# A change to a kernel

A Trainium2 kernel in raw Bass. Each change is traced through the code before it is run; then its result is given, and at the end why.

## The inputs

From the reference program:

~~~python
D_MODEL = 1024
BATCH = 1
SEQ = 1024
DEPTH = 1
D_MIX = D_MODEL
D_POOL = D_MIX // 2
D_CONV = D_MIX - D_POOL
POOL_WINDOWS = (2, 4, 8, 16)
N_POOL_GROUPS = len(POOL_WINDOWS)
POOL_GROUP = D_POOL // N_POOL_GROUPS
CONV_WIDTH = 31
N_CONV_HEADS = 4
CONV_HEAD = D_CONV // N_CONV_HEADS
D_IN = D_POOL + 2 * D_CONV
N_GROUPS = 4
EXPERTS_PER_GROUP = 8
N_EXPERTS = N_GROUPS * EXPERTS_PER_GROUP
TOP_K_FINE = 2
D_EXPERT = D_MODEL // 2
MOE_BLOCK = 128
D_PLE = 256
LN_EPS = 1e-5
DN_ALPHA = (2 * DEPTH) ** 0.25
DN_BETA = (8 * DEPTH) ** -0.25
kernel_name = "hybrid_pool_conv_hmoe_deepnorm"
_drawn_inputs = setup_inputs
def setup_inputs(seed: int = 0) -> dict:
    key = jax.random.key(seed)
    k = jax.random.split(key, 26)
    f32 = jnp.float32
    nrm = lambda kk, shape, s: jax.random.normal(kk, shape, f32) * s
    L = DEPTH
    return {
        "x": nrm(k[0], (BATCH, SEQ, D_MODEL), 1.0),
        "p": nrm(k[1], (DEPTH, BATCH, SEQ, D_PLE), 1.0),
        "w_in": nrm(k[2], (L, D_MODEL, D_IN), D_MODEL ** -0.5),
        "w_pool_mix": nrm(k[3], (L, N_POOL_GROUPS, POOL_GROUP, POOL_GROUP), POOL_GROUP ** -0.5),
        "pool_scale": 1.0 + nrm(k[4], (L, D_POOL), 0.1),
        "w_dw": nrm(k[5], (L, CONV_WIDTH, D_CONV), CONV_WIDTH ** -0.5),
        "b_dw": nrm(k[6], (L, D_CONV), 0.01),
        "conv_ln_g": 1.0 + nrm(k[7], (L, D_CONV), 0.05),
        "conv_ln_b": nrm(k[8], (L, D_CONV), 0.01),
        "w_out": nrm(k[9], (L, D_MIX, D_MODEL), D_MIX ** -0.5 * DN_BETA),
        "ln1_g": 1.0 + nrm(k[10], (L, D_MODEL), 0.05),
        "ln1_b": nrm(k[11], (L, D_MODEL), 0.01),
        "w_coarse": nrm(k[12], (L, D_MODEL, N_GROUPS), D_MODEL ** -0.5),
        "b_coarse": nrm(k[13], (L, N_GROUPS), 0.01),
        "w_fine": nrm(k[14], (L, D_MODEL, N_EXPERTS), D_MODEL ** -0.5),
        "b_fine": nrm(k[15], (L, N_EXPERTS), 0.01),
        "w_gate": nrm(k[16], (L, N_EXPERTS, D_MODEL, D_EXPERT), D_MODEL ** -0.5),
        "w_up": nrm(k[17], (L, N_EXPERTS, D_MODEL, D_EXPERT), D_MODEL ** -0.5),
        "w_down": nrm(k[18], (L, N_EXPERTS, D_EXPERT, D_MODEL), D_EXPERT ** -0.5 * DN_BETA),
        "ln2_g": 1.0 + nrm(k[19], (L, D_MODEL), 0.05),
        "ln2_b": nrm(k[20], (L, D_MODEL), 0.01),
        "w_ple_proj": nrm(k[21], (L, D_PLE, D_MODEL), D_PLE ** -0.5 * DN_BETA),
        "w_ple_gate": nrm(k[22], (L, D_MODEL, D_MODEL), D_MODEL ** -0.5),
        "ln3_g": 1.0 + nrm(k[23], (L, D_MODEL), 0.05),
        "ln3_b": nrm(k[24], (L, D_MODEL), 0.01),
    }
def setup_inputs(seed=0):
    import zlib
    import numpy as np
    out = dict(_drawn_inputs(seed))
    spreads = {}
    factors = {'b_dw': 8.0,
     'conv_ln_g': 3.51,
     'conv_ln_b': 23.682,
     'ln1_b': 4.179,
     'b_coarse': 25.034,
     'b_fine': 25.139,
     'ln2_b': 6.087,
     'ln3_b': 5.698}
    for name, (base, spread) in spreads.items():
        noise = np.random.default_rng([zlib.crc32(name.encode()), seed]).standard_normal(out[name].shape)
        drawn = base * np.exp(spread * noise) if base else spread * noise
        out[name] = __import__('jax').numpy.asarray(drawn.astype(out[name].dtype))
    for name, factor in factors.items():
        out[name] = (out[name] * factor).astype(out[name].dtype)
    return out
~~~

## The kernel

This version passes the check below. Parts that the changes do not touch are left out, as marked.

~~~python
import concourse.bass as bass
from concourse import mybir
from contextlib import ExitStack
P = 128
def build_block(nc, x, p, w_in, w_pool_mix, pool_scale, w_dw, b_dw, conv_ln_g, conv_ln_b, w_out,
                ln1_g, ln1_b, w_coarse, b_coarse, w_fine, b_fine, w_gate, w_up, w_down,
                ln2_g, ln2_b, w_ple_proj, w_ple_gate, ln3_g, ln3_b, out, *debug):
    f32, f32r, i32 = mybir.dt.float32, mybir.dt.float32r, mybir.dt.int32
    ALU, ACT, AX = mybir.AluOpType, mybir.ActivationFunctionType, mybir.AxisListType
    ADD, SUB, MUL = ALU.add, ALU.subtract, ALU.mult
    _, S, D = x.shape
    TT = S // P
    KC = D // P
    HALF = S // 2
    DEPTH = p.shape[0]
    DP = p.shape[3]
    KP = DP // P
    NPG = w_pool_mix.shape[1]
    DPOOL = NPG * P
    DCONV = w_dw.shape[2]
    HEADS = DCONV // P
    TAPS = w_dw.shape[1]
    WINDOWS = [2 << g for g in range(NPG)]
    NG = w_coarse.shape[2]
    NE = w_fine.shape[2]
    EG = NE // NG
    NR = NG + NE
    FE = w_gate.shape[3]
    KF = FE // P
    KH = KC // 2
    BT = 64
    MAXB = 64
    IN_FLIGHT = 3
    SLOTS = 3
    ROUND = NG * SLOTS
    NG_TURN = ROUND // NG
    ALPHA = float((2 * DEPTH) ** 0.25)
    EPS = 1e-5
    BIG = 8192.0
    NPRM = TAPS + 4
    PAD = TAPS - 1
    WPAD = 16
    ctx = ExitStack()
    with ctx:
        RING = 16512
        GU = KC * 2 * FE * 4
        WD = KF * D * 4
        SLOT = GU + WD
        FIX = RING + SLOTS * SLOT
        def at(name, shape, dt, offset):
            return nc.alloc_sbuf_tensor_at(name, shape, dt, offset=offset)
# ... lines 52 to 54 left out
        def fix(name, shape, dt=f32):
            size = 4
            for n in shape[1:]:
                size *= n
            a = at(name, shape, dt, top[0])
            top[0] += (size + 31) // 32 * 32
            return a
        xh = fix("xh", [P, TT, D])
# ... lines 63 to 65 left out
        before = fix("before", [P, P])
        prm = fix("prm", [P, HEADS, NPRM])
        wr = fix("wr", [P, KC, NR])
        rbias = fix("rbias", [P, NR])
        io64 = fix("io64", [P, MAXB])
        iolo = fix("iolo", [P, P])
        tokA = fix("tokA", [P, 2, TT])
        tokB = fix("tokB", [P, 2, TT])
        halfv = fix("halfv", [P, 1])
        thr = fix("thr", [P, S // BT])
        rev4 = fix("rev4", [P, NG])
        rev8 = fix("rev8", [P, EG])
        rcnt = fix("rcnt", [P, WPAD])
        epsv = fix("epsv", [P, 1])
# ... lines 80 to 86 stand in the diff
        sidx = fix("sidx", [P, 1], i32)
        SCR = top[0]
        SCR_END = 229368
        xTh = at("xTh", [P, KC, S], f32r, RING)
        xTl = at("xTl", [P, KC, S], f32r, RING + SLOT)
        mixT = at("mixT", [P, KC, S], f32, RING + 2 * SLOT)
        P0, P1, P2 = (RING + s * SLOT + GU for s in range(SLOTS))
        wch = [at(f"wch{j}", [P, KC, P], f32r, P0 + j * 4096) for j in range(3)]
        wcl = [at(f"wcl{j}", [P, KC, P], f32r, (P0 + 3 * 4096, P1, P1 + 4096)[j]) for j in range(3)]
        win2 = at("win2", [P, S], f32, P1 + 8192)
        win3 = at("win3", [P, S], f32, P1 + 12288)
        wcs = [at(f"wcs{j}", [P, KC, P], f32, P2 + j * 4096) for j in range(3)]
        yv = at("yv", [P, S], f32, FIX + 4 * 4096)
# ... lines 100 to 104 left out
        def scratch(name, shape, dt=f32):
            size = 4
            for n in shape[1:]:
                size *= n
            a = at(name, shape, dt, scr[0])
            scr[0] += (size + 31) // 32 * 32
            if scr[0] > SCR_END:
                raise ValueError(name)
            return a
# ... lines 114 to 130 left out
        hTt = scratch("hTt", [P, KC, P])
# ... lines 132 to 169 left out
        tpre = tiny("tpre", [P, TT + 1, NE])
        nbf = tiny("nbf", [P, NE])
        incl = tiny("incl", [P, NE])
        cmp16 = tiny("cmp16", [P, NE, S // BT])
# ... lines 174 to 194 stand in the diff
        pTh = [scratch(f"pTh{b}", [P, KP, P], f32r) for b in range(2)]
        pTl = [scratch(f"pTl{b}", [P, KP, P], f32r) for b in range(2)]
        turn3 = scratch("turn3", [P, 1])
        st2 = scratch("st2", [P, 2, 6])
        mv2 = scratch("mv2", [P, 2])
        st3 = scratch("st3", [P, 2, 6])
        mv3 = scratch("mv3", [P, 2])
        sd3 = scratch("sd3", [P, 2])
        ps = ctx.enter_context(nc.psum_tensor("ps", [P, 8, 512], f32))
        def bank(b, n=1):
            return ps[:, b, :] if n == 1 else ps[:, b:b + n, :].rearrange("q b n -> q (b n)")
        h_dram = nc.dram_tensor("h_dram", [2 * S, D // 2], f32, kind="Internal").ap()
        y_dram = nc.dram_tensor("y_dram", [4 * S, D // 2], f32, kind="Internal").ap()
        def sem(name):
            return ctx.enter_context(nc.semaphore(name))
# ... lines 210 to 259 left out
        lg_ready = sem("lg_ready")
# ... lines 261 to 276 left out
        part_in = [[sem(f"part_in{s}_{m}") for m in range(6)] for s in range(SLOTS)]
        gath = sem("gath")
        gidx_ready = sem("gidx_ready")
        sidx_ready = sem("sidx_ready")
        hbt_done = sem("hbt_done")
        hbt_ready = sem("hbt_ready")
        gu_done = sem("gu_done")
        silu_ready = sem("silu_ready")
        gact_ready = sem("gact_ready")
        at_done = sem("at_done")
        at_ready = sem("at_ready")
# ... lines 288 to 294 stand in the diff
        yp_in = [sem(f"yp_in{b}") for b in range(2)]
        pt_in = [sem(f"pt_in{b}") for b in range(2)]
        v2_ready = sem("v2_ready")
# ... lines 298 to 303 stand in the diff
        gate_done = sem("gate_done")
        ple_done = sem("ple_done")
        n3_ready = sem("n3_ready")
        m3_ready = sem("m3_ready")
        sig3_ready = sem("sig3_ready")
        z3_ready = sem("z3_ready")
# ... lines 310 to 314 left out
        def passes(dst, ah, al, bh, bl, first, last):
            nc.tensor.matmul(dst, ah, bh, start=first, stop=False)
# ... lines 317 to 330 left out
        def bc_row(v):
            return v.rearrange("a n -> (a n)").rearrange("(o n) -> o n", o=1).broadcast_to([P, v.shape[1]])
        @block.sync
        def _(sp):
            w_in_v = w_in[0].rearrange("(k q) n -> q k n", q=P)
            def chunk(j, i):
                sp.dma_start(wcs[j][:, :, :], w_in_v[:, :, bass.ds(chunk_col(j, i), P)]).then_inc(wc_in[j], 16)
            x_v = x[0].rearrange("(t q) d -> q t d", q=P)
            def load_x(c, done):
                sp.dma_start(xh[:, 2 * c:2 * c + 2, :], x_v[:, 2 * c:2 * c + 2, :]).then_inc(done, 16)
# ... lines 341 to 351 left out
            sp.wait_ge(wcl_ready[2], HEADS)
# ... lines 353 to 357 left out
            sp.dma_start(g1[:, :], bc_row(ln1_g)).then_inc(ln1_in, 16)
            sp.dma_start(b1[:, :], bc_row(ln1_b)).then_inc(ln1_in, 16)
            sp.dma_start(xh[:, 0:TT // 2, :], x_v[:, 0:TT // 2, :]).then_inc(x_again[0], 16)
# ... lines 361 to 363 left out
            def piece(v, s, m, turn=0):
                e, g = NG_TURN * turn + v // NG, v % NG
                if m < 4:
                    src = (wg_v, wu_v)[m % 2]
                    ks = slice(m // 2 * KH, (m // 2 + 1) * KH)
                    dst = gu_w[s][:, ks, m % 2, :]
                else:
                    src = wd_v
                    ks = slice((m - 4) * KF // 2, (m - 3) * KF // 2)
                    dst = wd_w[s][:, ks, :]
# ... lines 374 to 378 left out
            sp.wait_ge(conv_out, HEADS)
            sp.dma_start(xh[:, TT // 2:TT, :], x_v[:, TT // 2:TT, :]).then_inc(x_again[1], 16)
            h_rows = h_dram.rearrange("(t q c) n -> t q (c n)", q=P, c=2)
            def store_h(t, b, _):
                sp.wait_ge(h_ready, t + 1)
                sp.dma_start(h_rows[bass.ds(t, 1), :, :].rearrange("a q n -> (a q) n"), hb[b][:, :]).then_inc(h_stored[b], 16)
# ... lines 385 to 389 left out
            first = [(v, m) for v in range(SLOTS) for m in range(4)] + [(SLOTS - 1, 4), (SLOTS - 1, 5)]
# ... lines 391 to 397 left out
            def next_expert(v, turn):
                s, r = v % SLOTS, ROUND // SLOTS * turn + v // SLOTS
                sp_end = sp.value_load(bnd[0:1, bass.ds(ROUND * turn + v - (SLOTS - 1), 1)], min_val=1, max_val=MAXB)
                for m in range(6):
                    if m == 0:
                        sp.wait_ge(gu_done, sp_end)
                    if m == 4:
                        sp.wait_ge(down_done, sp_end)
# ... lines 406 to 409 left out
                    else:
                        sp.wait_ge(part_in[SLOTS - 1][m + 6 - IN_FLIGHT], 16 * r)
                    piece(v, s, m, turn)
            with sp.Fori(0, (NE - SLOTS) // ROUND) as turn:
                for v in range(SLOTS, SLOTS + ROUND):
# ... lines 415 to 429 stand in the diff
            out_rows = out.rearrange("a (t q) n -> (a t) q n", q=P)
            def load_tile(t, b):
# ... lines 432 to 439 stand in the diff
                    sp.wait_ge(yt_done, t + 1)
                    load_tile(t + 2, b)
                sp.wait_ge(o_ready, t + 1)
                sp.dma_start(out_rows[bass.ds(t, 1), :, :].rearrange("a q n -> (a q) n"), ob[b][:, :]).then_inc(o_stored[b], 16)
# ... lines 444 to 447 left out
        def _(pool):
            n_own = [0]
            def own(ins):
                n_own[0] += 1
                ins.then_inc(pool_own, 1)
                pool.wait_ge(pool_own, n_own[0])
# ... lines 454 to 460 left out
            pool.dma_start(wr[:, :, 0:NG], w_coarse[0].rearrange("(k q) n -> q k n", q=P)).then_inc(small_in, 16)
            pool.dma_start(wr[:, :, NG:NR], w_fine[0].rearrange("(k q) n -> q k n", q=P)).then_inc(small_in, 16)
            pool.dma_start(rbias[:, 0:NG], bc_row(b_coarse)).then_inc(small_in, 16)
            pool.dma_start(rbias[:, NG:NR], bc_row(b_fine)).then_inc(small_in, 16)
# ... lines 465 to 491 left out
            def windows(g):
                pool.wait_ge(up_ready, 2 * (g + 1))
                src, pad = upT, WPAD
# ... lines 495 to 500 left out
                while w < WINDOWS[g]:
                    dst = dsts[n % 2]
# ... lines 503 to 514 left out
                nc.gpsimd.tensor_tensor(pooled[:, :], cur_sum[:, 0:S], upT[:, WPAD:WPAD + S], SUB).then_inc(pooled_ready, 1)
# ... lines 516 to 523 left out
            for k in range(KC):
                pool.wait_ge(woh_ready, k + 1)
                nc.gpsimd.tensor_tensor(wol[:, k, :], wos[k % 2][:, :], woh[:, k, :].bitcast(f32), SUB).then_inc(wol_ready, 1)
# ... lines 527 to 533 left out
            def gather(n):
                nc.gpsimd.tensor_copy(gidx[:, :], gtab[:, bass.ds(n, 1)]).then_inc(gidx_ready, 1)
                pool.wait_ge(gidx_ready, n + 1)
                pool.reg_alu(bound, nil, 2 * S - 1, ADD)
                nc.gpsimd.indirect_dma_start(
                    out=hblk[:, :], out_offset=None, in_=h_dram,
                    in_offset=bass.IndirectOffsetOnAxis(ap=gidx[:, 0:1], axis=0),
                    bounds_check=bound, oob_is_err=False).then_inc(gath, 16)
            def scatter(n, first=False):
                if not first:
                    pool.wait_ge(scat, n * 16)
                nc.gpsimd.tensor_copy(sidx[:, :], stab[:, bass.ds(n, 1)]).then_inc(sidx_ready, 1)
                pool.wait_ge(sidx_ready, n + 1)
                pool.wait_ge(y_ready, n + 1)
                pool.reg_alu(bound, nil, 4 * S - 1, ADD)
                nc.gpsimd.indirect_dma_start(
                    out=y_dram, out_offset=bass.IndirectOffsetOnAxis(ap=sidx[:, 0:1], axis=0),
                    in_=yb[:, :], in_offset=None,
                    bounds_check=bound, oob_is_err=False).then_inc(scat, 16)
            pool.wait_ge(h_stored[0], 16 * TT // 2)
            pool.wait_ge(h_stored[1], 16 * TT // 2)
            gather(0)
# ... lines 556 to 565 stand in the diff
            def scale_shift(t, b, _):
                pool.wait_ge(n3_ready, t + 1)
                nc.gpsimd.tensor_tensor(ob[b][:, :], ob[b][:, :], g3[:, :], MUL).then_inc(m3_ready, 1)
                pool.wait_ge(m3_ready, t + 1)
                nc.gpsimd.tensor_tensor(ob[b][:, :], ob[b][:, :], b3[:, :], ADD).then_inc(o_ready, 1)
            pairs(pool, scale_shift)
        @block.scalar
        def _(act):
            CP = ACT.Copy
            def high(j, i):
                act.wait_ge(wc_in[j], 16 * (i + 1))
                nc.scalar.activation(wch[j][:, :, :], wcs[j][:, :, :], CP).then_inc(wch_ready[j], 1)
            for t in range(TT):
                act.wait_ge(xt_done, t + 1)
                nc.scalar.activation(xTh[:, :, t * P:(t + 1) * P],
                                     bank(4 + 2 * (t % 2), 2).rearrange("q (k m) -> q k m", k=KC), CP).then_inc(xh_ready, 1)
# ... lines 582 to 591 left out
            def pool_input(i, th):
# ... lines 593 to 595 left out
                nc.scalar.activation(upT[:, WPAD + th * HALF:WPAD + (th + 1) * HALF], bank(4 + th), CP).then_inc(up_ready, 1)
            def pool_output(i):
                for th in range(2):
                    act.wait_ge(mix_done, 2 * i + th + 1)
                    nc.scalar.activation(mixT[:, i, th * HALF:(th + 1) * HALF],
                                         bank(6 + th), CP, scale=prm[:, i, NPRM - 1:NPRM]).then_inc(mix_ready, 1)
            def head_square(i):
                act.wait_ge(dev_ready, i + 1)
                nc.scalar.activation(sqr[:, :, :].rearrange("q t m -> q (t m)"), yv[:, :], ACT.Square).then_inc(sq_ready, 1)
            def head_deviation(i):
                act.wait_ge(var_done, i + 1)
                nc.scalar.activation(csd[:, :], bank(6)[:, 0:TT], ACT.Sqrt, bias=epsv[:, :]).then_inc(csd_ready, 1)
            def head_swish(i):
                act.wait_ge(yn_ready, i + 1)
                nc.scalar.activation(mixT[:, i + NPG, :], yv[:, :], ACT.Silu,
                                     scale=cur[i % 2][:, TAPS + 1:TAPS + 2], bias=cur[i % 2][:, TAPS + 2:TAPS + 3]).then_inc(conv_out, 1)
# ... lines 612 to 618 left out
            for i in range(1, HEADS):
                gate_sigmoid(i)
                if i < HEADS - 1:
                    high(0, i + 1)
                    high(1, i + 1)
                pool_output(i - 1)
                head_square(i - 1)
                pool_input(i, 0)
                head_deviation(i - 1)
                pool_input(i, 1)
                if i < HEADS - 1:
                    high(2, i + 1)
                head_swish(i - 1)
            def w_out_high(k):
# ... lines 633 to 643 stand in the diff
            def evac_ht(t, b):
                act.wait_ge(ht_done, t + 1)
                nc.scalar.activation(hTt[:, :, :], bank(4, 2).rearrange("q (k m) -> q k m", k=KC), CP).then_inc(ht_ready, 1)
            act.wait_ge(conv_out, HEADS)
            act.wait_ge(mix_ready, 2 * NPG)
            split_mix(0, 0)
            def proj_tile(t, b, at_least):
                if at_least < TT - 1:
# ... lines 652 to 663 stand in the diff
            nc.scalar.activation(ce[:, :, :], cd[:, :, :], ACT.Exp).then_inc(ce_ready, 1)
            act.wait_ge(m2_ready, 1)
            nc.scalar.activation(ex[:, :], m2[:, :], ACT.Exp).then_inc(ex_ready, 1)
            act.wait_ge(tab_ready, 1)
            act_blocks = act.value_load(bnd[0:1, NE:NE + 1], min_val=NE, max_val=MAXB - 1)
            def act_block(n, first=False):
# ... lines 670 to 672 left out
                nc.scalar.activation(aT[:, :, :, :].rearrange("q c h m -> q (c h m)"), bank(2)[:, 0:FE // 2], CP).then_inc(at_ready, 1)
                act.wait_ge(down_done, n + 1)
                if not first:
                    act.wait_ge(scat, n * 16)
                nc.scalar.activation(yb[:, :], bank(3), CP).then_inc(y_ready, 1)
# ... lines 678 to 687 stand in the diff
                    if not first:
                        act.wait_ge(z3_ready, t)
# ... lines 690 to 703 stand in the diff
        def _(dve):
            V = nc.vector
            n_own = [0]
            def own(ins):
                n_own[0] += 1
                ins.then_inc(dve_own, 1)
                dve.wait_ge(dve_own, n_own[0])
            for t in range(TT):
                dve.wait_ge(xh_ready, t + 1)
                cols = slice(t * P, (t + 1) * P)
                V.tensor_tensor(xTl[:, :, cols], bank(4 + 2 * (t % 2), 2).rearrange("q (k m) -> q k m", k=KC),
                                xTh[:, :, cols].bitcast(f32), SUB).then_inc(xl_ready, 1)
            dve.wait_ge(prm_done, 1)
            V.tensor_copy(prm[:, :, :].rearrange("q h n -> q (h n)"), bank(7)[:, 0:HEADS * NPRM]).then_inc(prm_ready, 1)
# ... lines 718 to 721 left out
            def deviation(i):
                dve.wait_ge(mean_done, 2 * (i + 1))
                V.tensor_tensor(yv[:, :], yv[:, :], bank(6, 2), SUB).then_inc(dev_ready, 1)
            def inverse(i):
# ... lines 726 to 728 left out
                V.tensor_tensor(diag[:, :, :], ident[:, :].unsqueeze(1).broadcast_to([P, TT, P]),
                                crs[:, :].unsqueeze(2).broadcast_to([P, TT, P]), MUL).then_inc(diag_ready, 1)
            def normalise(i):
                dve.wait_ge(inv_done, 2 * (i + 1))
                V.tensor_tensor(yv[:, :], yv[:, :], bank(6, 2), MUL).then_inc(yn_ready, 1)
            def conv_head(i):
# ... lines 735 to 739 left out
                for th in range(2):
# ... lines 741 to 743 left out
                    V.tensor_tensor(uT[:, PAD + th * HALF:PAD + (th + 1) * HALF], bank(th), sig1[:, cols], MUL).then_inc(u_ready, 1)
# ... lines 745 to 748 left out
                V.tensor_scalar(acc0[:, :], uT[:, 0:S], c[:, 0:1], c[:, TAPS:TAPS + 1], MUL, ADD).then_inc(conv_step, 1)
                V.tensor_scalar(acc1[:, :], uT[:, 1:1 + S], c[:, 1:2], None, MUL).then_inc(conv_step, 1)
                for j in range(2, TAPS):
# ... lines 752 to 759 left out
                    V.scalar_tensor_tensor(acc[:, :], uT[:, j:j + S], c[:, j:j + 1], acc[:, :], MUL, ADD).then_inc(conv_step, 1)
# ... lines 761 to 763 left out
                V.tensor_tensor(yv[:, :], acc0[:, :], acc1[:, :], ADD).then_inc(conv_ready, 1)
            NORM_AT = (6, 14, 22)
            for i in range(HEADS):
                conv_head(i)
            deviation(HEADS - 1)
            inverse(HEADS - 1)
            normalise(HEADS - 1)
# ... lines 771 to 779 stand in the diff
            for c in range(2):
                dve.wait_ge(x_again[c], 16)
            LN1 = 5
            def proj_tile(t, b, at_least):
                xt = xh[:, bass.ds(t, 1), :].rearrange("q a n -> q (a n)")
                if at_least >= 1:
                    dve.wait_ge(h_ready, t)
                if at_least < TT - 1:
                    if at_least >= 1:
# ... lines 789 to 791 left out
                V.scalar_tensor_tensor(vt1[:, :], xt, ALPHA, bank(2 * b, 2), MUL, ADD).then_inc(v1_ready, 1)
# ... lines 793 to 803 left out
                V.tensor_scalar(vt1[:, :], vt1[:, :], mv1[:, 0:1], sd1[:, 1:2], SUB, MUL).then_inc(ln1_own, 1)
                dve.wait_ge(ln1_own, n + 4)
                V.tensor_tensor(vt1[:, :], vt1[:, :], g1[:, :], MUL).then_inc(ln1_own, 1)
                dve.wait_ge(ln1_own, n + 5)
                if at_least >= 2:
                    dve.wait_ge(h_stored[b], (t - b) * 8)
# ... lines 810 to 819 stand in the diff
            def over(a, *shape):
                return a.broadcast_to([P, *shape])
            own(V.tensor_reduce(cm[:, :], coarse, op=ALU.max, axis=AX.X))
            V.tensor_tensor(cd[:, :, :], coarse, over(cm[:, :].unsqueeze(2), TT, NG), SUB).then_inc(cd_ready, 1)
            dve.wait_ge(cd_ready, 1)
            own(V.tensor_scalar(ohg[:, :, :], cd[:, :, :], 0.0, None, ALU.is_ge))
            own(V.tensor_tensor(ohg[:, :, :], ohg[:, :, :], over(rev4[:, :].unsqueeze(1), TT, NG), MUL))
            own(V.tensor_reduce(cm[:, :], ohg[:, :, :], op=ALU.max, axis=AX.X))
            own(V.tensor_tensor(ohg[:, :, :], over(rev4[:, :].unsqueeze(1), TT, NG), over(cm[:, :].unsqueeze(2), TT, NG), ALU.is_equal))
            own(V.tensor_tensor(gsel[:, :, :, :], fine, over(ohg[:, :, :].unsqueeze(3), TT, NG, EG), MUL))
            own(V.tensor_reduce(sel[:, :, :], gsel[:, :, :, :].rearrange("q t g e -> q t e g"), op=ADD, axis=AX.X))
            own(V.tensor_reduce(cm[:, :], sel[:, :, :], op=ALU.max, axis=AX.X))
            own(V.tensor_tensor(sel[:, :, :], sel[:, :, :], over(cm[:, :].unsqueeze(2), TT, EG), SUB))
# ... lines 833 to 846 left out
            V.tensor_tensor(both[:, :, :], onehot[:, 0, :, :, :].rearrange("q t e g -> q t (e g)"),
                            onehot[:, 1, :, :, :].rearrange("q t e g -> q t (e g)"), ADD).then_inc(oneh_ready, 1)
# ... lines 849 to 869 left out
            for k in range(2):
                own(V.tensor_tensor(onehot[:, k, :, :, :].rearrange("q t e g -> q t (e g)"),
                                    onehot[:, k, :, :, :].rearrange("q t e g -> q t (e g)"), base[:, :, :], MUL))
                own(V.tensor_reduce(posf[:, k * TT:(k + 1) * TT], onehot[:, k, :, :, :].rearrange("q t e g -> q t (e g)"),
                                    op=ADD, axis=AX.X))
# ... lines 875 to 877 left out
            own(V.scalar_tensor_tensor(posf[:, :], hif[:, :], -float(BT), posf[:, :], MUL, ADD))
# ... lines 879 to 881 left out
            own(V.tensor_tensor(ohlo[:, :, :], over(iolo[:, :].unsqueeze(1), 2 * TT, P), over(posf[:, :].unsqueeze(2), 2 * TT, P), ALU.is_equal))
            own(V.tensor_tensor(ohhi[:, :, :], over(io64[:, :].unsqueeze(1), 2 * TT, MAXB), over(hif[:, :].unsqueeze(2), 2 * TT, MAXB), ALU.is_equal))
            for c, tok in ((0, tokA), (1, tokB)):
# ... lines 885 to 891 stand in the diff
            def h_block(n):
                dve.wait_ge(hbt_done, n)
                V.tensor_copy(hTb[:, :, :, :].rearrange("q c h m -> q (c h m)"), bank(1)).then_inc(hbt_ready, 1)
            h_block(1)
            with dve.Fori(0, dve_blocks) as n:
# ... lines 897 to 906 stand in the diff
                dve.wait_ge(sig3_ready, 2 * (t + 1))
                dve.wait_ge(ple_done, t + 1)
                if at_least >= 1:
# ... lines 910 to 916 stand in the diff
                dve.wait_ge(ln3_own, n + 3)
                V.memset(turn3[:, :], 0.0)
                V.bn_aggr(mv3[:, :], st3[:, :, :].rearrange("q c s -> q (c s)")).then_inc(var3_ready, 1)
# ... lines 920 to 923 left out
                if at_least >= 2:
                    dve.wait_ge(o_stored[b], (t - b) * 8)
                V.tensor_scalar(ob[b][:, :], z3[:, :], mv3[:, 0:1], sd3[:, 0:1], SUB, MUL).then_inc(n3_ready, 1)
            def norm_tile(t, b, at_least):
# ... lines 928 to 933 stand in the diff
                dve.wait_ge(v2_ready, t + 1)
                for c in range(2):
                    V.bn_stats(st2[:, c, :], yt[b][:, c * 512:(c + 1) * 512]).then_inc(ln2_own, 1)
                dve.wait_ge(ln2_own, n + 3)
                V.memset(turn3[:, :], 0.0)
                V.bn_aggr(mv2[:, :], st2[:, :, :].rearrange("q c s -> q (c s)")).then_inc(var2_ready, 1)
                dve.wait_ge(sd2_ready, t + 1)
                dve.wait_ge(var2_ready, t + 1)
                V.reciprocal(sd3[:, 1:2], sd3[:, 1:2]).then_inc(ln2_own, 1)
                dve.wait_ge(ln2_own, n + 4)
                V.tensor_scalar(yt[b][:, :], yt[b][:, :], mv2[:, 0:1], sd3[:, 1:2], SUB, MUL).then_inc(ln2_own, 1)
                dve.wait_ge(ln2_own, n + 5)
                V.tensor_tensor(yt[b][:, :], yt[b][:, :], g2[:, :], MUL).then_inc(y2_own, 1)
                dve.wait_ge(y2_own, t + 1)
                V.tensor_tensor(yt[b][:, :], yt[b][:, :], b2[:, :], ADD).then_inc(y2_ready, 1)
            norm_tile(0, 0, 0)
            def last_tile(t, b, at_least):
                dve.wait_ge(yth_ready, t + 1)
                V.tensor_tensor(pTl[b][:, :, :], bank(2)[:, 0:DP].rearrange("q (k m) -> q k m", k=KP),
# ... lines 953 to 962 stand in the diff
        def _(pe):
            T = nc.tensor
            pe.wait_ge(ident_ready, 1)
            def x_tile(t):
# ... lines 967 to 970 left out
                for k in range(KC):
                    ins = T.transpose(ps[:, 4 + 2 * (t % 2) + k // 4, (k % 4) * P:(k % 4 + 1) * P], xh[:, t, k * P:(k + 1) * P], ident[:, :])
                ins.then_inc(xt_done, 1)
            def z_chunk(j, i, first=False, halves=(0, 1)):
# ... lines 975 to 980 left out
                for th in halves:
                    cols = slice(th * HALF, (th + 1) * HALF)
                    for k in range(KC):
                        ins = passes(bank(2 * j + th), wch[j][:, k, :], wcl[j][:, k, :], xTh[:, k, cols], xTl[:, k, cols], k == 0, k == KC - 1)
                    ins.then_inc(z_done[j], 1)
            def pool_mix(g):
# ... lines 987 to 990 left out
                for th in range(2):
                    T.matmul(bank(6 + th), wmix[:, g, :], pooled[:, th * HALF:(th + 1) * HALF], start=True, stop=True).then_inc(mix_done, 1)
            def head_mean(i):
                pe.wait_ge(mix_ready, 2 * (i + 1))
                pe.wait_ge(conv_ready, i + 1)
                for th in range(2):
                    T.matmul(bank(6 + th), meanw[:, :], yv[:, th * HALF:(th + 1) * HALF], start=True, stop=True).then_inc(mean_done, 1)
            def head_variance(i):
                pe.wait_ge(sq_ready, i + 1)
                for t in range(TT):
                    ins = T.matmul(bank(6)[:, t:t + 1], sqr[:, t, :], meanw[:, 0:1], start=True, stop=True)
                ins.then_inc(var_done, 1)
# ... lines 1003 to 1018 left out
            for h in range(HEADS):
                ins = T.transpose(bank(7)[:, h * NPRM:(h + 1) * NPRM], rows[:, h * P:(h + 1) * P], ident[0:NPRM, 0:NPRM])
            ins.then_inc(prm_done, 1)
# ... lines 1022 to 1034 left out
            pool_mix(HEADS - 1)
            head_mean(HEADS - 1)
            head_variance(HEADS - 1)
            head_inverse(HEADS - 1)
            pe.wait_ge(wol_ready, KC)
            pe.wait_ge(small_in, 80)
            def route(t, b):
                pe.wait_ge(h_ready, t + 1)
# ... lines 1043 to 1070 stand in the diff
            T.matmul(bank(1)[:, 0:TT * NE], ones[:, :], M, start=True, stop=True).then_inc(rank_done, 1)
            pe.wait_ge(oh_ready, 2)
            for a in range(2 * TT):
                ins = T.matmul(bank(0)[:, 0:2 * MAXB], ohlo[:, a, :], ohab[:, a, :, :].rearrange("q c n -> q (c n)"),
                               start=(a == 0), stop=(a == 2 * TT - 1))
            ins.then_inc(tab_done, 1)
            pe.wait_ge(tab_ready, 1)
            def h_block(n):
                pe.wait_ge(gath, 16 * n)
                for c in range(KC // 2):
                    ins = T.transpose(bank(1)[:, c * P:(c + 1) * P], hblk[:, c * P:(c + 1) * P], ident[:, :])
                ins.then_inc(hbt_done, 1)
            def expert_block(n, s, r):
                pe.wait_ge(hbt_ready, n + 1)
                for k in range(KC):
# ... lines 1086 to 1088 left out
                    for j in range(2):
                        ins = T.matmul(ps[j * BT:(j + 1) * BT, 0, :].rearrange("q (c n) -> q c n", c=2),
                                       hTb[:, k % KH, k // KH, :], gu_w[s][:, k, :, j * (FE // 2):(j + 1) * (FE // 2)],
                                       start=(k == 0), stop=(k == KC - 1))
                ins.then_inc(gu_done, 1)
                h_block(n + 2)
                pe.wait_ge(gact_ready, n + 1)
                for c in range(KF // 2):
                    ins = T.transpose(bank(2)[:, c * P:(c + 1) * P], gact[:, c * P:(c + 1) * P], ident[:, :])
                ins.then_inc(at_done, 1)
                pe.wait_ge(at_ready, n + 1)
                for k in range(KF):
                    if k % (KF // 2) == 0:
                        pe.wait_ge(part_in[s][4 + k // (KF // 2)], 16 * (r + 1))
                    for j in range(2):
                        ins = T.matmul(ps[j * BT:(j + 1) * BT, 3, :], aT[:, k % (KF // 2), k // (KF // 2), :],
                                       wd_w[s][:, k, j * (D // 2):(j + 1) * (D // 2)],
                                       start=(k == 0), stop=(k == KF - 1))
                ins.then_inc(down_done, 1)
            h_block(1)
            def expert(e, s, r):
                lo = pe.value_load(bnd[0:1, bass.ds(e, 1)], min_val=0, max_val=MAXB)
                hi = pe.value_load(bnd[0:1, bass.ds(e + 1, 1)], min_val=1, max_val=MAXB)
# ... lines 1112 to 1118 left out
            pe.wait_ge(wgl_ready, KC + KP)
            def turn(t, b, at_least):
                pe.wait_ge(pt_in[b], (t - b) * 8 + 16)
                pe.wait_ge(y2_ready, t + 1)
# ... lines 1123 to 1126 left out
                for k in range(KC):
                    ins = T.transpose(ps[:, k // 4, (k % 4) * P:(k % 4 + 1) * P], yt[b][:, k * P:(k + 1) * P], ident[:, :])
                ins.then_inc(yt_done, 1)
            def gate(t, b, at_least):
                pe.wait_ge(ytl_ready, t + 1)
                for c in range(2):
# ... lines 1133 to 1135 left out
                    for k in range(KC):
                        ins = passes(bank(3 + c), yTh[b][:, k, :], yTl[b][:, k, :], wgh[:, k, cols], wgl[:, k, cols], k == 0, k == KC - 1)
# ... lines 1138 to 1140 left out
                for c in range(2):
                    cols = slice(c * 512, (c + 1) * 512)
                    for k in range(KP):
                        ins = passes(bank(5 + c), pTh[b][:, k, :], pTl[b][:, k, :], wph[:, k, cols], wpl[:, k, cols], k == 0, k == KP - 1)
                ins.then_inc(ple_done, 1)
            def last_tile(t, b, at_least):
                turn(t, b, at_least)
                if at_least >= 1:
                    gate(t - 1, 1 - b, at_least - 1)
# ... lines 1150 to 1170 left out
~~~

## The check

Each version is built for the chip and then run in the instruction-level simulator with its race detector on. The run must end, and the outputs must be finite and agree with the reference within bounds. A version can fail by a data race, a semaphore race, a deadlock, NaN or inf, wrong values, a read of memory that it has not written, or a refusal by the build. The simulator fills memory that was never written with NaN and refuses most reads of bytes that still belong to an earlier tile. The race detector takes semaphore waits and drains, with what follows from them, as order. Queue order serves between TensorE's matmuls and transposes, except in the row-tile case below; on another engine it does not order a compute instruction's write after an earlier compute instruction's read, whatever the distance. It also counts as data races, when nothing orders them, two engines on one PSUM bank and 32-partition quadrant, reads included; two matmuls from different row tiles of one tiling mode into one bank and quadrant; and two Pool instructions in which different Q7 cores both read or both write the same 16 partitions, the cores being counted from each operand's start partition. A wait on an engine's compute instruction covers its earlier compute instructions. Most reads of SBUF or PSUM bytes last written under another tensor's name are refused, padding included.

## Change 1, to the kernel above

~~~diff
--- before.py
+++ after.py
@@ -80,7 +80,7 @@
         onev = fix("onev", [P, NE])
         lg = fix("lg", [P, TT, NR])
         wts = fix("wts", [P, 2, TT])
-        gtab = fix("gtab", [P, MAXB], i32)
+        gtab = fix("gtab", [P, MAXB + 1], i32)
         stab = fix("stab", [P, MAXB], i32)
         bnd = fix("bnd", [P, NE + 1], i32)
         gidx = fix("gidx", [P, 1], i32)
@@ -174,21 +174,22 @@
         posf = tiny("posf", [P, 2 * TT])
         posi = tiny("posi", [P, 2 * TT], i32)
         hif = tiny("hif", [P, 2 * TT])
+        wgr = at("wgr", [P, KC, D], f32, RING + 2 * SLOT)
+        wpr = at("wpr", [P, KP, D], f32, RING + 2 * SLOT + GU)
+        wgl = at("wgl", [P, KC, D], f32r, RING + 2 * SLOT)
+        wpl = at("wpl", [P, KP, D], f32r, RING + 2 * SLOT + GU)
+        wph = at("wph", [P, KP, D], f32r, RING + 2 * SLOT + GU + KP * D * 4)
         wgh = at("wgh", [P, KC, D], f32r, RING)
-        wgl = at("wgl", [P, KC, D], f32r, RING + 32768)
-        wph = at("wph", [P, KP, D], f32r, RING + 65536)
-        wpl = at("wpl", [P, KP, D], f32r, RING + 73728)
-        wgs = [at(f"wgs{b}", [P, D], f32, RING + 81920 + b * 4096) for b in range(2)]
-        yp = [at(f"yp{b}", [P, 2, D], f32, RING + 90112 + b * 8192) for b in range(2)]
-        yt = [at(f"yt{b}", [P, D], f32, RING + 106496 + b * 4096) for b in range(2)]
-        yTh = [at(f"yTh{b}", [P, KC, P], f32r, RING + 114688 + b * 4096) for b in range(2)]
-        yTl = [at(f"yTl{b}", [P, KC, P], f32r, RING + 122880 + b * 4096) for b in range(2)]
-        sg3 = at("sg3", [P, D], f32, RING + 131072)
-        z3 = at("z3", [P, D], f32, RING + 135168)
-        ob = [at(f"ob{b}", [P, D], f32, RING + 139264 + b * 4096) for b in range(2)]
+        yp = [at(f"yp{b}", [P, 2, D], f32, RING + GU + b * 8192) for b in range(2)]
+        yt = [at(f"yt{b}", [P, D], f32, RING + SLOT + b * 4096) for b in range(2)]
+        yTh = [at(f"yTh{b}", [P, KC, P], f32r, RING + SLOT + 8192 + b * 4096) for b in range(2)]
+        yTl = [at(f"yTl{b}", [P, KC, P], f32r, RING + SLOT + 16384 + b * 4096) for b in range(2)]
+        sg3 = at("sg3", [P, D], f32, RING + SLOT + 24576)
+        z3 = at("z3", [P, D], f32, RING + SLOT + 28672)
+        ob = [at(f"ob{b}", [P, D], f32, RING + SLOT + 32768 + b * 4096) for b in range(2)]
+        g2 = at("g2", [P, D], f32, RING + SLOT + 40960)
+        b2 = at("b2", [P, D], f32, RING + SLOT + 45056)
         scr[0] = SCR
-        g2 = scratch("g2", [P, D])
-        b2 = scratch("b2", [P, D])
         g3 = scratch("g3", [P, D])
         b3 = scratch("b3", [P, D])
         pt = [scratch(f"pt{b}", [P, DP]) for b in range(2)]
@@ -288,7 +289,7 @@
         down_done = sem("down_done")
         y_ready = sem("y_ready")
         scat = sem("scat")
-        wgs_in = [sem(f"wgs_in{b}") for b in range(2)]
+        ple_in = sem("ple_in")
         wgh_ready = sem("wgh_ready")
         wgl_ready = sem("wgl_ready")
         ln23_in = sem("ln23_in")
@@ -298,6 +299,7 @@
         var2_ready = sem("var2_ready")
         sd2_ready = sem("sd2_ready")
         y2_ready = sem("y2_ready")
+        y_kept = sem("y_kept")
         yt_done = sem("yt_done")
         yth_ready = sem("yth_ready")
         ytl_ready = sem("ytl_ready")
@@ -415,15 +417,14 @@
                     next_expert(v, turn)
             for v in range(SLOTS + (NE - SLOTS) // ROUND * ROUND, NE):
                 next_expert(v, 0)
+            last2 = (NE - 1) // SLOTS * SLOTS - 1
+            sp_end = sp.value_load(bnd[0:1, last2 + 1:last2 + 2], min_val=1, max_val=MAXB - 1)
+            sp.wait_ge(down_done, sp_end)
+            sp.dma_start(wgr[:, :, :], w_ple_gate[0].rearrange("(k q) n -> q k n", q=P)).then_inc(ple_in, 16)
+            sp.dma_start(wpr[:, :, :], w_ple_proj[0].rearrange("(k q) n -> q k n", q=P)).then_inc(ple_in, 16)
             sp_all = sp.value_load(bnd[0:1, NE:NE + 1], min_val=NE, max_val=MAXB - 1)
             sp.wait_ge(down_done, sp_all)
-            for k in range(KC + KP):
-                if k >= 2:
-                    sp.wait_ge(wgl_ready, k - 1)
-                src = w_ple_gate[0, k * P:(k + 1) * P, :] if k < KC else w_ple_proj[0, (k - KC) * P:(k - KC + 1) * P, :]
-                sp.dma_start(wgs[k % 2][:, :], src).then_inc(wgs_in[k % 2], 16)
-            sp.wait_ge(scat, sp_all * 16)
-            for v, dst in ((ln2_g, g2), (ln2_b, b2), (ln3_g, g3), (ln3_b, b3)):
+            for v, dst in ((ln2_g, g2), (ln2_b, b2)):
                 sp.dma_start(dst[:, :], bc_row(v)).then_inc(ln23_in, 16)
             y_rows = y_dram.rearrange("(t q c) n -> t q (c n)", q=P, c=4)
             p_rows = p[0].rearrange("a (t q) n -> (a t) q n", q=P)
@@ -432,8 +433,13 @@
                 sp.dma_start(yp[b][:, :, :].rearrange("q c n -> q (c n)"),
                              y_rows[bass.ds(t, 1), :, :].rearrange("a q n -> (a q) n")).then_inc(yp_in[b], 16)
                 sp.dma_start(pt[b][:, :], p_rows[bass.ds(t, 1), :, :].rearrange("a q n -> (a q) n")).then_inc(pt_in[b], 16)
+            sp.wait_ge(scat, sp_all * 16)
             load_tile(0, 0)
             load_tile(1, 1)
+            sp.wait_ge(gath, sp_all * 16 + 32)
+            sp.wait_ge(wgl_ready, 1)
+            for v, dst in ((ln3_g, g3), (ln3_b, b3)):
+                sp.dma_start(dst[:, :], bc_row(v)).then_inc(ln23_in, 16)
             def last(t, b, at_least):
                 if at_least < TT - 2:
                     sp.wait_ge(v2_ready, t + 1)
@@ -556,10 +562,12 @@
             n_blocks = pool.value_load(bnd[0:1, NE:NE + 1], min_val=NE, max_val=MAXB - 1)
             pool.wait_ge(hbt_done, 1)
             gather(1)
+            pool.wait_ge(hbt_done, 2)
+            gather(2)
             scatter(0, first=True)
             with pool.Fori(1, n_blocks) as n:
-                pool.wait_ge(hbt_done, n + 1)
-                gather(n + 1)
+                pool.wait_ge(hbt_done, n + 2)
+                gather(n + 2)
                 scatter(n)
             pool.wait_ge(scat, n_blocks * 16)
             pool.wait_ge(ln23_in, 64)
@@ -633,11 +641,16 @@
                 act.wait_ge(wos_in[k % 2], 16 * (k // 2 + 1))
                 nc.scalar.activation(woh[:, k, :], wos[k % 2][:, :], CP).then_inc(woh_ready, 1)
             act.wait_ge(z_done[2], 2 * HEADS)
-            for k in range(KC):
+            w_out_high(0)
+            w_out_high(1)
+            pool_output(HEADS - 1)
+            w_out_high(2)
+            w_out_high(3)
+            head_square(HEADS - 1)
+            w_out_high(4)
+            head_deviation(HEADS - 1)
+            for k in range(5, KC):
                 w_out_high(k)
-            pool_output(HEADS - 1)
-            head_square(HEADS - 1)
-            head_deviation(HEADS - 1)
             head_swish(HEADS - 1)
             def split_mix(t, b):
                 nc.scalar.activation(mh[b][:, :, :], mixT[:, :, tile_cols(t)], CP).then_inc(mh_ready, 1)
@@ -652,12 +665,12 @@
                     if at_least >= 1:
                         act.wait_ge(op_done, t)
                     split_mix(t + 1, 1 - b)
+                if at_least >= 1:
+                    evac_ht(t - 1, 1 - b)
                 act.wait_ge(var1_ready, t + 1)
                 nc.scalar.activation(sd1[:, 0:1], mv1[:, 1:2], ACT.Sqrt, bias=epsv[:, :]).then_inc(sd1_ready, 1)
                 act.wait_ge(h_ready, t + 1)
                 nc.scalar.activation(xh[:, bass.ds(t, 1), :].rearrange("q a n -> q (a n)"), hb[b][:, :], CP, scale=ALPHA).then_inc(h_kept, 1)
-                if at_least >= 1:
-                    evac_ht(t - 1, 1 - b)
             pairs(act, proj_tile)
             evac_ht(TT - 1, 1)
             act.wait_ge(cd_ready, 1)
@@ -678,10 +691,12 @@
             act_block(0, first=True)
             with act.Fori(1, act_blocks) as n:
                 act_block(n)
-            for k in range(KC + KP):
-                act.wait_ge(wgs_in[k % 2], 16 * (k // 2 + 1))
-                dst = wgh[:, k, :] if k < KC else wph[:, k - KC, :]
-                nc.scalar.activation(dst, wgs[k % 2][:, :], CP).then_inc(wgh_ready, 1)
+            act.wait_ge(ple_in, 32)
+            act.wait_ge(down_done, act_blocks)
+            for k in range(KP):
+                nc.scalar.activation(wph[:, k, :], wpr[:, k, :], CP).then_inc(wgh_ready, 1)
+            for k in range(KC):
+                nc.scalar.activation(wgh[:, k, :], wgr[:, k, :], CP).then_inc(wgh_ready, 1)
             def finish_tile(t, first=False):
                 for c in range(2):
                     act.wait_ge(gate_done, 2 * t + c + 1)
@@ -690,14 +705,20 @@
                     nc.scalar.activation(sg3[:, c * 512:(c + 1) * 512], bank(3 + c), ACT.Sigmoid).then_inc(sig3_ready, 1)
                 act.wait_ge(var3_ready, t + 1)
                 nc.scalar.activation(sd3[:, 0:1], mv3[:, 1:2], ACT.Sqrt, bias=epsv[:, :]).then_inc(sd3_ready, 1)
-            def last_tile(t, b, at_least):
+            def deviation2(t):
                 act.wait_ge(var2_ready, t + 1)
                 nc.scalar.activation(sd3[:, 1:2], mv2[:, 1:2], ACT.Sqrt, bias=epsv[:, :]).then_inc(sd2_ready, 1)
+            def last_tile(t, b, at_least):
+                act.wait_ge(y2_ready, t + 1)
+                nc.scalar.activation(xh[:, bass.ds(t, 1), :].rearrange("q a n -> q (a n)"), yt[b][:, :], CP, scale=ALPHA).then_inc(y_kept, 1)
                 act.wait_ge(yt_done, t + 1)
                 nc.scalar.activation(pTh[b][:, :, :], bank(2)[:, 0:DP].rearrange("q (k m) -> q k m", k=KP), CP)
                 nc.scalar.activation(yTh[b][:, :, :], bank(0, 2).rearrange("q (k m) -> q k m", k=KC), CP).then_inc(yth_ready, 1)
+                if at_least < TT - 1:
+                    deviation2(t + 1)
                 if at_least >= 1:
                     finish_tile(t - 1, first=(at_least == 1))
+            deviation2(0)
             pairs(act, last_tile)
             finish_tile(TT - 1)
         @block.vector
@@ -771,9 +792,9 @@
             def split_mix(t, b):
                 dve.wait_ge(mh_ready, t + 1)
                 V.tensor_tensor(ml[b][:, :, :], mixT[:, :, tile_cols(t)], mh[b][:, :, :].bitcast(f32), SUB).then_inc(ml_ready, 1)
-            def logits(t):
+            def logits(t, b):
                 dve.wait_ge(rt_done, t + 1)
-                V.tensor_tensor(lg[:, bass.ds(t, 1), :].rearrange("q a n -> q (a n)"), bank(6)[:, 0:NR], rbias[:, :], ADD).then_inc(lg_ready, 1)
+                V.tensor_tensor(lg[:, bass.ds(t, 1), :].rearrange("q a n -> q (a n)"), bank(6 + b)[:, 0:NR], rbias[:, :], ADD).then_inc(lg_ready, 1)
             dve.wait_ge(ln1_in, 32)
             dve.wait_ge(small_in, 80)
             split_mix(0, 0)
@@ -810,10 +831,11 @@
                     dve.wait_ge(h_kept, t - 1)
                     dve.wait_ge(ht_done, t - 1)
                 V.tensor_tensor(hb[b][:, :], vt1[:, :], b1[:, :], ADD).then_inc(h_ready, 1)
-                if at_least >= 1:
-                    logits(t - 1)
+                if at_least >= 2:
+                    logits(t - 2, b)
             pairs(dve, proj_tile)
-            logits(TT - 1)
+            logits(TT - 2, 0)
+            logits(TT - 1, 1)
             dve.wait_ge(lg_ready, TT)
             coarse = lg[:, :, 0:NG]
             fine = lg[:, :, NG:NR].rearrange("q t (g e) -> q t g e", g=NG)
@@ -885,7 +907,8 @@
                 V.tensor_tensor(ohab[:, :, c, :], ohhi[:, :, :],
                                 over(tok[:, :, :].rearrange("q k t -> q (k t)").unsqueeze(2), 2 * TT, MAXB), MUL).then_inc(oh_ready, 1)
             dve.wait_ge(tab_done, 1)
-            own(V.tensor_scalar(gtab[:, :], bank(0)[:, 0:MAXB], halfv[:, :], None, ADD))
+            own(V.memset(gtab[:, MAXB:MAXB + 1], int(BIG)))
+            own(V.tensor_scalar(gtab[:, 0:MAXB], bank(0)[:, 0:MAXB], halfv[:, :], None, ADD))
             V.tensor_scalar(stab[:, :], bank(0)[:, MAXB:2 * MAXB], halfv[:, :], None, ADD).then_inc(tab_ready, 1)
             dve.wait_ge(tab_ready, 1)
             dve_blocks = dve.value_load(bnd[0:1, NE:NE + 1], min_val=NE, max_val=MAXB - 1)
@@ -897,10 +920,13 @@
                 dve.wait_ge(silu_ready, n + 1)
                 V.tensor_tensor(gact[:, :], sg[:, :], bank(0)[:, FE // 2:FE], MUL).then_inc(gact_ready, 1)
                 h_block(n + 2)
-            for k in range(KC + KP):
+            for k in range(KP + KC):
                 dve.wait_ge(wgh_ready, k + 1)
-                hi, lo = (wgh[:, k, :], wgl[:, k, :]) if k < KC else (wph[:, k - KC, :], wpl[:, k - KC, :])
-                V.tensor_tensor(lo, wgs[k % 2][:, :], hi.bitcast(f32), SUB).then_inc(wgl_ready, 1)
+                if k < KP:
+                    whole, hi, lo = wpr[:, k, :], wph[:, k, :], wpl[:, k, :]
+                else:
+                    whole, hi, lo = wgr[:, k - KP, :], wgh[:, k - KP, :], wgl[:, k - KP, :]
+                V.tensor_tensor(lo, whole, hi.bitcast(f32), SUB).then_inc(wgl_ready, 1)
             dve.wait_ge(ln23_in, 64)
             def finish_tile(t, b, at_least):
                 n = t * 4
@@ -910,7 +936,8 @@
                     dve.wait_ge(n3_ready, t)
                 V.tensor_tensor(z3[:, :], sg3[:, :], bank(5, 2), MUL).then_inc(ln3_own, 1)
                 dve.wait_ge(ln3_own, n + 1)
-                V.scalar_tensor_tensor(z3[:, :], yt[b][:, :], ALPHA, z3[:, :], MUL, ADD).then_inc(z3_ready, 1)
+                dve.wait_ge(y_kept, t + 1)
+                V.tensor_tensor(z3[:, :], xh[:, bass.ds(t, 1), :].rearrange("q a n -> q (a n)"), z3[:, :], ADD).then_inc(z3_ready, 1)
                 dve.wait_ge(z3_ready, t + 1)
                 for c in range(2):
                     V.bn_stats(st3[:, c, :], z3[:, c * 512:(c + 1) * 512]).then_inc(ln3_own, 1)
@@ -928,6 +955,9 @@
                 n = t * 5
                 xt = xh[:, bass.ds(t, 1), :].rearrange("q a n -> q (a n)")
                 dve.wait_ge(yp_in[b], (t - b) * 8 + 16)
+                if at_least >= 2:
+                    dve.wait_ge(y_kept, t - 1)
+                    dve.wait_ge(yt_done, t - 1)
                 V.scalar_tensor_tensor(xt, yp[b][:, 0, :], wts[:, 0, bass.ds(t, 1)], xt, MUL, ADD).then_inc(ln2_own, 1)
                 dve.wait_ge(ln2_own, n + 1)
                 V.scalar_tensor_tensor(yt[b][:, :], yp[b][:, 1, :], wts[:, 1, bass.ds(t, 1)], xt, MUL, ADD).then_inc(v2_ready, 1)
@@ -953,10 +983,10 @@
                                 pTh[b][:, :, :].bitcast(f32), SUB)
                 V.tensor_tensor(yTl[b][:, :, :], bank(0, 2).rearrange("q (k m) -> q k m", k=KC),
                                 yTh[b][:, :, :].bitcast(f32), SUB).then_inc(ytl_ready, 1)
+                if at_least < TT - 1:
+                    norm_tile(t + 1, 1 - b, at_least + 1)
                 if at_least >= 1:
                     finish_tile(t - 1, 1 - b, at_least - 1)
-                if at_least < TT - 1:
-                    norm_tile(t + 1, 1 - b, at_least + 1)
             pairs(dve, last_tile)
             finish_tile(TT - 1, 1, TT - 1)
         @block.tensor
@@ -1043,28 +1073,30 @@
                 for k in range(KC):
                     ins = T.transpose(ps[:, 4 + k // 4, (k % 4) * P:(k % 4 + 1) * P], hb[b][:, k * P:(k + 1) * P], ident[:, :])
                 ins.then_inc(ht_done, 1)
-            def route_mm(t, b, first):
+            def route_mm(t, b):
                 pe.wait_ge(ht_ready, t + 1)
-                if not first:
-                    pe.wait_ge(lg_ready, t)
                 for k in range(KC):
-                    ins = T.matmul(bank(6)[:, 0:NR], hTt[:, k, :], wr[:, k, :], start=(k == 0), stop=(k == KC - 1))
+                    ins = T.matmul(bank(6 + b)[:, 0:NR], hTt[:, k, :], wr[:, k, :], start=(k == 0), stop=(k == KC - 1))
                 ins.then_inc(rt_done, 1)
             def proj_tile(t, b, at_least):
                 pe.wait_ge(ml_ready, t + 1)
                 if at_least >= 2:
                     pe.wait_ge(v1_ready, t - 1)
                 for c in range(2):
+                    if c and at_least >= 2:
+                        route_mm(t - 2, b)
                     for k in range(KC):
                         ins = passes(bank(2 * b + c), mh[b][:, k, :], ml[b][:, k, :], woh[:, k, c * 512:(c + 1) * 512],
                                      wol[:, k, c * 512:(c + 1) * 512], k == 0, k == KC - 1)
                 ins.then_inc(op_done, 1)
                 if at_least >= 1:
                     route(t - 1, 1 - b)
-                    route_mm(t - 1, 1 - b, at_least == 1)
             pairs(pe, proj_tile)
+            pe.wait_ge(lg_ready, TT - 3)
+            route_mm(TT - 2, 0)
             route(TT - 1, 1)
-            route_mm(TT - 1, 1, False)
+            pe.wait_ge(lg_ready, TT - 2)
+            route_mm(TT - 1, 1)
             pe.wait_ge(oneh_ready, 1)
             M = both[:, :, :].rearrange("q t e -> q (t e)")
             T.matmul(bank(0)[:, 0:TT * NE], before[:, :], M, start=True, stop=True)
~~~

### Trace

1. Hunks in order.
 - `gtab` goes from 64 to 65 columns.
 - The last-phase tensors move: `wgr`/`wgl` share bytes, `wpr`/`wpl` share bytes, `g2`/`b2` enter slot 1, and `g3`, `b3`, `pt` and the rest of that scratch move 8192 bytes lower.
 - Semaphores `ple_in` and `y_kept` appear; `wgs_in` goes.
 - SP loads the gate weights early into slot 2 and loads `g3`/`b3` late.
 - Pool gathers one block further ahead.
 - ACT interleaves `w_out_high` with the last head, moves `evac_ht`, splits whole weights, adds `deviation2` and writes `xh` again.
 - DVE `logits` lags two tiles on bank 6+b; a column is set in `gtab`; weight order changes; `finish_tile` reads `xh`; `norm_tile` comes first.
 - PE puts `route_mm(t - 2, b)` between the halves of `proj_tile`.

2. Layout. GU = 8·2·512·4 = 32768, WD = 16384, SLOT = 49152. `wgr` fills slot 2's GU; `wpr` 8192 plus `wph` 8192 fill its WD and end at FIX. `wgh` is slot 0's GU; `yp`, 2·8192, is its WD. Slot 1: `yt` 0, `yTh` 8192, `yTl` 16384, `sg3` 24576, `z3` 28672, `ob` 32768, `g2` 40960, `b2` 45056, ending at 49152. No live overlap except the intended pairs. `gtab` takes 288 bytes for 256, so SCR rises by 32; the scratch totals of other phases are left out.

3. Is slot 2 free at the early load? `last2` = 31//3·3−1 = 29, and 29 % 3 = 2; expert 30 uses slot 0 and 31 slot 1. `bnd[30]` is the end of expert 29, so `sp.wait_ge(down_done, sp_end)` covers its last matmul and, by that wait, PE's earlier reads. No later piece goes to slot 2. Closed.

4. Slots 0 and 1: ACT writes `wgh` after `act.wait_ge(down_done, act_blocks)`; SP writes `g2`, `b2`, `yp` after `down_done` reaches `sp_all`. `yt`, `sg3`, `z3`, `ob` all descend from those.

5. The shared bytes. ACT reads `wpr[k]`/`wgr[k]` and increments `wgh_ready`; DVE waits k+1, reads the same chunk and writes `wpl`/`wgl` over it. Both engines take the two `wph` chunks first and then eight `wgh`. No whole chunk is read after its low part replaces it, so no read crosses names. PE waits for ten. `ple_in` is waited only at 32, its total.

6. Gathers. With N blocks: 0, 1, 2, then n+2 for n = 1..N−1, ending at N+1; that is N+2 gathers, and SP's `sp_all * 16 + 32` matches. PE runs `h_block` 1..N+1, so `hbt_done` ends at N+1, which the last gather waits for. N ≤ 63 gives index 64, inside 65 columns. Column 64 holds 8192, above 2047, and out of bounds is not an error here. DVE's `memset` precedes `tab_ready`.
 Only one gather is in flight: gather m waits `hbt_done` m, and PE reached that through `gath` 16·m. That also frees `gidx`.

7. Can Pool deadlock? `gather(2)` waits for `h_block(2)`, which PE runs in block 0 before its down projection and which needs only gather 1. In trip n, `hbt_done` n+2 needs block n's first half; that needs block n−1's ACT and DVE work, and `scatter(n-1)` was already issued. No cycle.

8. `g3`/`b3` at SCR: after the full `gath` count, no gather still writes `hblk`. `wgl_ready` 1 follows all DVE `h_block` copies and, through `wgh_ready`, ACT's block loop. `pt` moves to SCR+8192 and loads after `scat` and `down_done` only. Which block-phase scratch lies there is left out; `yb` would be covered by `scat`. The printed lines show no overlap with `hblk` or `hTb`. `ln23_in` still totals 64, and SP's new waits need neither consumer of it.

9. ACT's last head: `w_out_high(2)` now follows `pool_output(3)`, `(4)` follows the square, and `(5)` the deviation. Do those need the later `woh`? PE's pool mix, mean, variance and inverse for head 3 precede `pe.wait_ge(wol_ready, KC)`; DVE's deviation precedes the projection; Pool's windows precede its `wol` loop. No back edge appears.

10. Routing. PE at tile t: first half, `route_mm(t-2)`, second half, `route(t-1)`.
 - Banks 4–5: `route(1)` at t=2 follows `route_mm(0)`, which waited `ht_ready` 1. The tail gives `route(7)` after `ht_ready` 7.
 - `hTt`: ACT's `evac_ht(t-1)` waits `ht_done` t, which follows `route_mm(t-2)` on PE and covers its read.
 - Bank 6+b: at t=4, `route_mm(2)` replaces tile 0's logits. `ml_ready` 5 comes from DVE in tile 3, after `logits(0)` at the end of tile 2. In the tail, `lg_ready` 5 covers logits 4 (bank 6), and 6 covers logits 5 (bank 7).
 - ACT issues `split_mix(t+1)` before `evac_ht(t-1)`, so PE and DVE are not starved; `h_ready` t needs only ACT's earlier tile.
 - `logits(6,0)`, `logits(7,1)` complete `lg_ready` 8.

11. Final loop, `yt`. `norm_tile(t+1)` overwrites the buffer of t−1 before `finish_tile(t-1)`. That finish now reads `xh`, filled by ACT with ALPHA·yt after `y2_ready`, and waits `y_kept`. The overwrite waits `y_kept` t and `yt_done` t, covering both readers. `xh[t]`'s old value is last read by DVE before `y2_ready`. Values agree: ALPHA·y + z3.

12. Final loop, cycles. DVE at t needs the load of t+1, which SP issues in `last(t-1)` after `o_ready` t−1, hence after `finish_tile(t-2)`, run in DVE's previous tile. ACT's `deviation2(t+1)` follows `yth_ready` t+1; DVE's `var2_ready` t+2 follows it, then `sd2_ready`. ACT's `finish_tile(t-1)` comes after, as on DVE. At t=0 `deviation2(0)` stands alone; at t=7 neither side issues another. `sd3` columns are separate, and `var2_ready` covers DVE's earlier column-1 reads.

13. Banks 5–6: `y2_ready` no longer implies that the previous finish read them. PE's guard in `gate` before the `bank(5 + c)` matmuls would be in lines left out; no printed line shows it missing. Banks 0–2 are covered by `y2_ready` t+2, after DVE's low-part reads.

14. Weighing: no printed line yields a fault. The riskiest new access is `norm_tile`'s early write of `yt`, closed by `dve.wait_ge(y_kept, t - 1)` and `dve.wait_ge(yt_done, t - 1)`. The residual doubts are `pt`'s lower address and PE's unprinted guard on banks 5–6. The forecast is a pass.

Verdict before the run: it passes the check (chance of passing: 75 in 100).

### Result

The version passed the check.

## Why change 1 passed

A near version failed with a data race:

~~~text
RaceCondition: Single-core race (core 0)
WRITE(g3_177) without proper synchronization with prior op WRITE(hTb_128) which is DVE instruction #409, but this WRITE is only synchronized with DVE instructions through #408. The current op is SDMA packets on HWDGE queue of SP (qSPDynamicHW) engines 0,1,2,3,4,5,6,7,8,9,10,11,12,13,14,15 (#236 on engine 0).
Prior Instruction I-2408 : DVE TensorCopy wait:S[hbt_done]>=R[DVE_tmp_2405] out=[dt.float32@hTb_128_set:[[512, 128], [1, 512]]] in=[dt.float32@ps_set+512:[[4096, 128], [1, 512]]]  update:S[hbt_ready]++1
[cut]
~~~

From that version to this one:

~~~diff
--- before.py
+++ after.py
@@ -438,4 +438,5 @@
             load_tile(1, 1)
             sp.wait_ge(gath, sp_all * 16 + 32)
+            sp.wait_ge(wgl_ready, 1)
             for v, dst in ((ln3_g, g3), (ln3_b, b3)):
                 sp.dma_start(dst[:, :], bc_row(v)).then_inc(ln23_in, 16)
@@ -705,7 +706,8 @@
                 act.wait_ge(var3_ready, t + 1)
                 nc.scalar.activation(sd3[:, 0:1], mv3[:, 1:2], ACT.Sqrt, bias=epsv[:, :]).then_inc(sd3_ready, 1)
-            def last_tile(t, b, at_least):
+            def deviation2(t):
                 act.wait_ge(var2_ready, t + 1)
                 nc.scalar.activation(sd3[:, 1:2], mv2[:, 1:2], ACT.Sqrt, bias=epsv[:, :]).then_inc(sd2_ready, 1)
+            def last_tile(t, b, at_least):
                 act.wait_ge(y2_ready, t + 1)
                 nc.scalar.activation(xh[:, bass.ds(t, 1), :].rearrange("q a n -> q (a n)"), yt[b][:, :], CP, scale=ALPHA).then_inc(y_kept, 1)
@@ -713,6 +715,9 @@
                 nc.scalar.activation(pTh[b][:, :, :], bank(2)[:, 0:DP].rearrange("q (k m) -> q k m", k=KP), CP)
                 nc.scalar.activation(yTh[b][:, :, :], bank(0, 2).rearrange("q (k m) -> q k m", k=KC), CP).then_inc(yth_ready, 1)
+                if at_least < TT - 1:
+                    deviation2(t + 1)
                 if at_least >= 1:
                     finish_tile(t - 1, first=(at_least == 1))
+            deviation2(0)
             pairs(act, last_tile)
             finish_tile(TT - 1)
~~~

The fragile place is the load of `g3` and `b3`. After the change they come first at `SCR`, and the near version's message shows that `g3` shares bytes with `hTb`, the block loop's operand buffer.

SP's `sp.wait_ge(gath, sp_all * 16 + 32)` covers all N+2 gathers. The last one is issued after `hbt_done` reaches N+1, a count raised by PE's transposes. DVE's last `h_block` copy into `hTb` waits for that same count, so the gather and the copy are siblings: neither waits for the other. The message says this: the write of `g3_177` is ordered with DVE only through #408, while the `hTb_128` write is #409, a TensorCopy waiting on `hbt_done` and incrementing `hbt_ready`.

The version that passes adds `sp.wait_ge(wgl_ready, 1)` before the two loads. DVE first raises `wgl_ready` after its block loop, so that wait takes in the last copy. The deciding rule is the check's own: semaphore waits give order, and a wait on an engine's compute instruction covers its earlier compute instructions. PE's reads of `hTb` were already covered by `down_done` at `sp_all`.

On a chip. No chip run of this version is shown, and a pass in the simulator leaves that open.

The trace in hindsight. The forecast was right. Step 8 bears on the near version's race: it places `g3` and `b3` at `SCR` and notes that `wgl_ready` 1 "follows all DVE `h_block` copies", an order that the near version lacked. Step 14 names the overwrite of `yt` as riskiest, but the near run failed at `g3`.

One number is false. Step 1: the scratch does not move "8192 bytes lower"; `gtab` raises `SCR` by 32, so the net move is 8160.

Steps 8 and 13 left `pt`'s lower address and PE's guard on banks 5–6 to lines left out, and step 9 leaned on unprinted loops. The pass settles these doubts for the simulator.

To carry over. When a tensor loaded by DMA moves onto scratch of an earlier phase, list the last writer and last readers of those bytes on each engine. A wait on a count that also releases the last writer does not show that this writer has finished.
